# A change to a kernel

A Trainium2 kernel in raw Bass. Each change is traced through the code before it is run; then its result is given, and at the end why.

## The inputs

From the reference program:

~~~python
D_MODEL = 1024
BATCH = 1
SEQ = 512
DEPTH = 2
N_MEM = 256
NORM_EPS = 1e-6
A_HEAD_DIM = 64
A_WIDTH = D_MODEL // 2
A_HEADS = A_WIDTH // A_HEAD_DIM
A_DECAY_LORA = 64
A_ICLR_LORA = 64
A_GATE_LORA = 128
A_COLS = 3 * A_WIDTH + A_DECAY_LORA + A_ICLR_LORA + A_GATE_LORA
A_GN_EPS = 64e-5
B_HEAD_DIM = 64
B_WIDTH = D_MODEL // 2
B_HEADS = B_WIDTH // B_HEAD_DIM
B_COLS = 4 * B_WIDTH
RET_CHUNK = 128
ROPE_BASE = 10000.0
HYB_COLS = A_COLS + B_COLS
C_HEAD_DIM = 64
C_V_DIM = 2 * C_HEAD_DIM
C_HEADS = D_MODEL // C_V_DIM
Q_BLOCK = 128
REL_BUCKETS = 32
REL_MAX_DIST = 128
X_HEADS = 4
X_HEAD_DIM = D_MODEL // X_HEADS
D_FF = 4 * D_MODEL
N_EVEN = (DEPTH + 1) // 2
N_ODD = DEPTH // 2
MEM_LEN = 256
EPS = 1e-6
NEG_INF = -1e30
FORCE_SCORE = 1e4
POOL_WIDTH = D_MODEL // 2
POOL_WINDOWS = (2, 4, 8, 16)
POOL_GROUPS = len(POOL_WINDOWS)
POOL_GROUP_DIM = POOL_WIDTH // POOL_GROUPS
DN_WIDTH = D_MODEL - POOL_WIDTH
DN_HEAD_DIM = 128
DN_HEADS = DN_WIDTH // DN_HEAD_DIM
def setup_inputs(seed=0):
    out = dict(first_inputs(seed))
    for name, value in second_inputs(seed + 1).items():
        if name != "x":
            out[name + "_2"] = value
    return out
def setup_inputs(seed=0):
    import zlib
    import numpy as np
    out = dict(_drawn_inputs(seed))
    spreads = {}
    factors = {'mem_norm_w': 8.0,
     'norm_cross_w': 8.0,
     'rwkv_w2': 5.689,
     'rwkv_ln_w': 6.351,
     'rwkv_ln_b': 4.937,
     'ret_ln_w': 5.169,
     'diff_lq1': 5.17,
     'diff_lq2': 8.0,
     'diff_ln_w': 6.114,
     'a_o_norm_2': 3.269,
     'c_ln_2': 3.265,
     'c_pe_k_2': 8.0,
     'c_pe_v_2': 2.906,
     'xa_ln_2': 8.0,
     'xa_mem_ln_2': 6.455}
    for name, (base, spread) in spreads.items():
        noise = np.random.default_rng([zlib.crc32(name.encode()), seed]).standard_normal(out[name].shape)
        drawn = base * np.exp(spread * noise) if base else spread * noise
        out[name] = jnp.asarray(drawn.astype(out[name].dtype))
    for name, factor in factors.items():
        out[name] = (out[name] * factor).astype(out[name].dtype)
    return out
~~~

## The kernel

This version passes the check below. Parts that the changes do not touch are left out, as marked.

~~~python
from contextlib import ExitStack, contextmanager
from functools import partial
import math
import numpy as np
import concourse.bass as bass
from concourse import mybir
F32 = mybir.dt.float32
F32R = mybir.dt.float32r
ACT = mybir.ActivationFunctionType
ALU = mybir.AluOpType
AX = mybir.AxisListType
P = 128
D = 1024
T = 512
M = 256
KD = D // P
NT = T // P
NM = M // P
FF = 4 * D
HALF = D // 2
EPS = 1e-6
# ... lines 22 to 27 left out
NSA_HEADS, NSA_GROUPS, HD = 16, 4, 64
# ... lines 29 to 31 left out
def columns(name, layer, c0, c1, pad=0):
# ... lines 33 to 74 left out
        for _, _, _, nk, _, _, padded in blocks:
# ... lines 76 to 84 left out
    out, at = {}, 0
# ... lines 86 to 89 left out
def constants():
    i = np.arange(P)
    same = lambda n: (i[:, None] // n) == (i[None, :] // n)
    c = {"masks": np.stack([np.eye(P), np.ones((P, P)), same(64)], 1)}
    row, col = (i % CH)[:, None], np.arange(CH)[None, :]
# ... lines 95 to 104 left out
    swap = np.zeros((P, P))
# ... lines 106 to 110 left out
    xi = np.exp(((t % P) + 1)[None, None, :] * lg[head][:, :, None])
    zeta = np.exp((P - 1 - i)[:, None] * np.repeat(lg, 64)[None, :])
# ... lines 113 to 121 left out
    tok = (P * np.arange(NT)[None, :] + i[:, None])[:, :, None]
# ... lines 123 to 142 left out
class Signal:
    def __init__(self, sem):
        self.sem, self.total, self.base = sem, 0, 0
    def up(self, n=1, times=1):
        self.total += n * times
        return n
    def at(self, n):
        return self.base + n
class Core:
    def __init__(self, nc, ctx, dram):
        self.nc, self.ctx, self.dram = nc, ctx, dram
        self.signals, self.uses = {}, {}
        self.where, _ = place_blocks(weight_plan())
        self.blocks = [b for stage_blocks in self.where.values() for b in stage_blocks]
        self.vec_at, nvec = vector_plan()
        sb = lambda name, shape, dt=F32: ctx.enter_context(nc.sbuf_tensor(name, shape, dt))
        self.ps = ctx.enter_context(nc.psum_tensor("ps", [P, 8, 512], F32))
        self.hT = sb("hT", [P, KD, T])
# ... lines 161 to 167 left out
        self.ident = self.masks[:, 0, :]
        self.ones = self.masks[:, 1, :]
        self.head_ones = self.masks[:, 2, :]
        self.before = self.tri[:, 0, :]
# ... lines 172 to 180 left out
    def counter(self, name):
        if name not in self.signals:
            self.signals[name] = Signal(self.ctx.enter_context(self.nc.semaphore(name)))
        return self.signals[name]
    def v(self, name, col=0):
        at = self.vec_at[name][0] + col
        return self.vec[:, at:at + 1]
    @contextmanager
    def memory(self):
        with ExitStack() as ctx:
            def sb(name, shape, dt=F32):
                self.uses[name] = self.uses.get(name, 0) + 1
                name = name if self.uses[name] == 1 else f"{name}_{self.uses[name]}"
                return ctx.enter_context(self.nc.sbuf_tensor(name, shape, dt))
            yield sb
    def begin(self, name):
        s = self.counter(name)
        s.base = s.total
        return s
    @contextmanager
    def stage(self, *names):
        signals = [self.begin(n) for n in names]
        with self.nc.Block() as block:
            yield (block, *signals)
    def link(self, eng, ins, done):
        ins.then_inc(done.sem, done.up())
        eng.wait_ge(done.sem, done.total)
    def load_block(self, sp, b, source=None, width=None, at=None):
# ... lines 209 to 232 left out
def bc(ap, axis, n):
    shape = list(ap.shape)
    return ap.unsqueeze(axis).broadcast_to(shape[:axis] + [n] + shape[axis:])
class Tables:
    def __init__(self, c, signal, *loads):
        self.c, self.loads = c, loads
        self.landed = c.begin(signal)
# ... lines 240 to 242 left out
    def wait(self, eng):
        eng.wait_ge(self.landed.sem, self.landed.at(16 * len(self.loads)))
def linear(c, name, x_hi, x_lo, n_tok, forms, act_evac=None, dve_evac=None, norm=None, side=None, tables=None, beside=None):
    blocks = c.where[name]
    shapes, tile = [], 0
    for (b, _, width), form in zip(blocks, forms):
# ... lines 249 to 253 left out
    for _, _, t0, n in shapes:
# ... lines 255 to 263 left out
        for i, part in enumerate(parts):
# ... lines 265 to 267 left out
    with c.stage("linear_tile_taken", "linear_tile_scaled") as (block, taken, scaled):
# ... lines 269 to 272 left out
            def _(sp):
                side.load(sp)
            @block.gpsimd
            def _(pool):
                side.lo_parts(pool)
# ... lines 278 to 286 left out
        def _(pe):
            for i, ((b, _, _), (form, w, t0, n)) in enumerate(zip(blocks, shapes)):
# ... lines 289 to 291 left out
                for j in range(n):
                    t = t0 + j
                    if t >= 4:
                        pe.wait_ge(taken.sem, taken.at(t - 3))
# ... lines 296 to 304 left out
                    for n_m, (a, x) in enumerate(products):
                        if norm and t == 0 and n_m % 3 == 0:
                            norm.wait_split(pe, n_m // 3)
# ... lines 308 to 315 left out
        def scale(dve, t, j, form, w):
            dve.wait_ge(c.tile_done.sem, first_tile + t + 1)
            dve.wait_ge(norm.row_ready.sem, norm.row_ready.at(1))
            if form == "T":
                ins = dve.tensor_tensor(c.ps[:, t % 4, 0:n_tok], c.ps[:, t % 4, 0:n_tok], norm.row, ALU.mult)
# ... lines 321 to 346 left out
        def _(act):
            work(act, c.make_hi, act_evac, act_side, late and (norm.late_roots, norm.late_row), None, beside and beside.act)
        @block.vector
        def _(dve):
            work(dve, c.make_lo, dve_evac, dve_side, late and (norm.late_sums, lambda dve: None), scale, beside and beside.dve)
class InverseRoots:
    def __init__(self, c, sums, dim, eps, col):
        self.c, self.sums, self.dim, self.eps = c, sums, dim, eps
        self.var, self.std, self.r, self.half, self.rstd = (col[:, i, :] for i in range(5))
        self.summed, self.var_ready, self.root_ready, self.step, self.ready = \
            (c.begin(n) for n in ("sum_ready", "var_ready", "root_ready", "root_step", "rstd_ready"))
    def root(self, act):
        act.wait_ge(self.var_ready.sem, self.var_ready.at(1))
        act.activation(self.std, self.var, ACT.Sqrt).then_inc(self.root_ready.sem, self.root_ready.up())
    def refine(self, dve):
        c, r, half, step = self.c, self.r, self.half, self.step
        dve.wait_ge(self.summed.sem, self.summed.at(1))
        c.link(dve, dve.tensor_scalar(self.var, self.sums, 1.0 / self.dim, self.eps, ALU.mult, ALU.add), self.var_ready)
        dve.wait_ge(self.root_ready.sem, self.root_ready.at(1))
        c.link(dve, dve.reciprocal(r, self.std), step)
        c.link(dve, dve.scalar_tensor_tensor(half, r, -0.5, r, ALU.mult, ALU.mult), step)
# ... lines 368 to 385 stand in the diff
        c.link(dve, dve.scalar_tensor_tensor(self.rstd, self.half, 1.5, self.r, ALU.add, ALU.mult), self.step)
class Norm:
    POOL = 3
    def __init__(self, c, src, n_tok, weight, out_hi, out_lo, buf, col, source=None, row=None):
        self.late, self.row = row is not None, row
        self.c, self.src, self.weight, self.hi, self.lo, self.buf, self.source = c, src, weight, out_hi, out_lo, buf, source
        self.n_tok, self.col = n_tok, col
    def start(self):
        c = self.c
        self.roots = InverseRoots(c, c.ps[:, 4, 0:self.n_tok // P], D, EPS, self.col)
        self.landed, self.square, self.added, self.spread, self.normed, self.hi_ready, self.lo_pool, self.lo_dve = \
            (c.begin(n) for n in ("source_landed", "square_ready", "square_added", "rstd_spread", "norm_ready", "norm_hi_ready",
                                  "norm_lo_ready_pool", "norm_lo_ready_dve"))
        self.row_ready = c.begin("norm_row_ready")
    def wait_split(self, pe, k):
        sem, n = (self.lo_pool, k + 1) if k < self.POOL else (self.lo_dve, k + 1 - self.POOL)
# ... lines 402 to 405 left out
    def squares(self, tiles, act):
        if self.source is not None and tiles[0] == 0:
            act.wait_ge(self.landed.sem, self.landed.at(16))
        for k in tiles:
            if self.late:
                self.wait_split(act, k)
            act.activation(self.buf[:, k, 0:self.n_tok], self.src[:, k, :], ACT.Square).then_inc(self.square.sem, self.square.up())
    def add_squares(self, tiles, dve):
        first = self.buf[:, 0, 0:self.n_tok]
        for k in tiles[tiles[0] == 0:]:
            dve.wait_ge(self.square.sem, self.square.at(k + 1))
            self.c.link(dve, dve.tensor_tensor(first, first, self.buf[:, k, 0:self.n_tok], ALU.add), self.added)
    def sums(self, pe):
# ... lines 419 to 421 left out
        mm.then_inc(self.roots.summed.sem, self.roots.summed.up())
    def spread_roots(self, pe):
        pe.wait_ge(self.roots.ready.sem, self.roots.ready.at(1))
# ... lines 425 to 427 left out
    def lo_part(self, eng, k, done):
        eng.wait_ge(self.hi_ready.sem, self.hi_ready.at(k + 1))
        eng.tensor_tensor(self.lo[:, k, :], self.buf[:, k, 0:self.n_tok], self.hi[:, k, :].bitcast(F32), ALU.subtract).then_inc(done.sem, done.up())
    def apply(self, tiles, dve):
# ... lines 432 to 434 left out
        for k in tiles:
# ... lines 436 to 438 left out
            else:
                ins = dve.scalar_tensor_tensor(dst, self.src[:, k, :], self.weight(k), self.c.ps[:, 5, 0:self.n_tok], ALU.mult, ALU.mult)
            ins.then_inc(self.normed.sem, self.normed.up())
# ... lines 442 to 445 left out
    def hi_parts(self, tiles, act):
        for k in tiles:
            act.wait_ge(self.normed.sem, self.normed.at(k + 1))
            act.activation(self.hi[:, k, :], self.buf[:, k, 0:self.n_tok], ACT.Copy).then_inc(self.hi_ready.sem, self.hi_ready.up())
# ... lines 450 to 455 left out
    def late_row(self, act):
        act.wait_ge(self.spread.sem, self.spread.at(1))
        act.activation(self.row, self.c.ps[:, 5, 0:self.n_tok], ACT.Copy).then_inc(self.row_ready.sem, self.row_ready.up())
# ... lines 459 to 466 left out
    def emit(self, block, first=None):
# ... lines 468 to 470 left out
        def _(sp):
            self.load(sp)
# ... lines 473 to 482 left out
        def _(dve):
            if not self.late:
                self.add_squares(range(KD), dve)
                self.roots.refine(dve)
            self.apply(range(KD), dve)
        if not self.late:
            @block.tensor
            def _(pe):
                self.sums(pe)
                self.spread_roots(pe)
        @block.gpsimd
        def _(pool):
            if first:
                c.make_lo(pool, first[0], first[2])
            if not in_place:
                self.lo_parts(pool)
def add_to_residual(c):
    def evac(dve, t, psum, done):
        dve.tensor_tensor(c.hT[:, t, :], c.hT[:, t, :], psum, ALU.add).then_inc(done.sem, done.up())
    return evac
class Split:
    late = False
    def __init__(self, c, src, hi, lo):
        self.c, self.src, self.hi, self.lo = c, src, hi, lo
    def wait_split(self, pe, k):
        pe.wait_ge(self.lo_ready[k % 2].sem, self.lo_ready[k % 2].at(k // 2 + 1))
    def emit(self, block, first=None):
        hi_ready, *self.lo_ready = (self.c.begin(n) for n in ("split_hi_ready", "split_lo_ready_dve", "split_lo_ready_pool"))
        @block.scalar
        def _(act):
            for k in range(KD):
                act.activation(self.hi[:, k, :], self.src[:, k, :], ACT.Copy).then_inc(hi_ready.sem, hi_ready.up())
# ... lines 515 to 520 left out
        def _(dve):
            lo_parts(dve, 0)
        @block.gpsimd
        def _(pool):
            lo_parts(pool, 1)
def mlp(c, name, weight):
    G = FF // 512
    blocks = c.where[name]
    b0, off0, _ = blocks[0]
    tile0 = c.tile_done.total
    ends, tiles = [], 0
# ... lines 532 to 535 left out
    with c.memory() as sb:
        x_hi, x_lo = sb("mlp_x_hi", [P, KD, T], F32R), sb("mlp_x_lo", [P, KD, T], F32R)
        norm = Norm(c, c.hT, T, weight, x_hi, x_lo, sb("norm_buf", [P, KD, T]), sb("norm_col", [P, 5, NT]), row=sb("norm_row", [P, T])[:, :])
# ... lines 539 to 541 left out
        with c.stage("relu_ready", "u_ready", "u_hi_ready", "u_lo_ready", "sum_taken") as \
# ... lines 543 to 560 left out
            first = lambda f: f(0)
# ... lines 562 to 692 left out
    x_hi, x_lo = sb("x_hi", [P, KD, T], F32R), sb("x_lo", [P, KD, T], F32R)
# ... lines 694 to 819 left out
def head_norm(c, y, n, heads, dim, eps, buf, center=False, gain=None, gate=None, out=None):
    w = P // heads
    N = n * NT * heads
# ... lines 823 to 825 left out
        col = sb("head_col", [P, 5, N])
        roots = InverseRoots(c, c.ps[:, 0, 0:N], dim, eps, col)
# ... lines 828 to 850 left out
        def _(act):
            for j in range(n):
                if center:
                    act.wait_ge(centered.sem, centered.at(j + 1))
                act.activation(buf[:, j, :], y[:, j, :], ACT.Square).then_inc(square.sem, square.up())
# ... lines 856 to 863 left out
        def _(act):
            roots.root(act)
# ... lines 866 to 881 left out
    H, lam_init = 8, 0.8 - 0.6 * math.exp(-0.3)
    with c.memory() as sb:
        o = sb("d_o", [P, H, T])
        gain = sb("d_gain", [P, 1])
# ... lines 886 to 911 left out
        self.c, self.bias, self.neg_lam, self.gain, self.H, self.lam_init = c, bias, neg_lam, gain, H, lam_init
        self.bucket, self.table, self.rows, self.flip = sb("d_bucket", [33, T + P]), sb("d_table", [33, H]), sb("d_rows", [H, T + P]), sb("d_flip", [P, P])
# ... lines 914 to 1048 left out
        def _(pool):
            for n, (i, h) in enumerate(units):
                x = prob[n % 3][:, 0, 0:P * (i + 1)]
                pool.wait_ge(attn_ready.sem, attn_ready.at(n + 1))
                pool.tensor_scalar(x, x, inv[:, n % 3, 0:1], 1.0, ALU.mult, ALU.mult).then_inc(scaled.sem, scaled.up())
# ... lines 1054 to 1093 left out
        def _(pe):
            for p in range(NT):
                for j in range(4):
                    mm = pe.transpose(c.ps[:, p, P * j:P * j + P], src[:, j, P * p:P * p + P], c.ident)
                mm.then_inc(turned.sem, turned.up())
        @block.scalar
        def _(act):
            for p in range(NT):
                act.wait_ge(turned.sem, turned.at(p + 1))
                act.activation(dst[:, p, :], c.ps[:, p, :], ACT.Copy).then_inc(taken.sem, taken.up())
# ... lines 1104 to 1106 left out
    halves = (slice(0, 64), slice(64, 128))
    ready_after = lambda n: 2 * U + 2 * min(n, steps - U) + max(n - steps + U, 0)
    part = lambda ap, b, s: ap.rearrange("p i (n s m) -> p i n s m", s=2, m=1 << b)[:, :, :, s, :]
# ... lines 1110 to 1198 left out
        tables = Tables(c, "lora_landed", (lora[:, :], "rwkv_lora"), (g2[:, :], "rwkv_g2"))
# ... lines 1200 to 1205 left out
                def _(dve):
                    dve.memset(pad[:, :, 0:1], 0.0).then_inc(edge_set.sem, edge_set.up())
# ... lines 1208 to 1235 left out
            def _(pe):
                for j in range(4):
                    pe.matmul(c.ps[:, j, :], g2[:, P * j:P * j + P], gd, start=True, stop=True).then_inc(gate_ready.sem, gate_ready.up())
# ... lines 1239 to 1250 left out
def rwkv_prepare(c, sh, r, k, v, gd, a, kk, lw, tok_b, tok_k, tok_v, chunk_decay, tables, cum, e, lora, sb):
# ... lines 1252 to 1254 left out
    with c.stage("tanh_ready", "lora_done", "sigmoid_ready") as (block, tanh_ready, lora_done, sigmoid_ready):
        @block.sync
        def _(sp):
            head_tables.issue(sp)
# ... lines 1259 to 1267 left out
        def _(pe):
            tables.wait(pe)
            pe.wait_ge(tanh_ready.sem, tanh_ready.at(1))
            for j in range(4):
                cols = slice(P * j, P * j + P)
                pe.matmul(c.ps[:, j, :], lora[0:64, cols], sh[0:64, 12, :], start=True, stop=True).then_inc(lora_done.sem, lora_done.up())
                pe.matmul(c.ps[:, 4 + j, :], lora[64:128, cols], sh[64:128, 12, :], start=True, stop=True).then_inc(lora_done.sem, lora_done.up())
    var, std, r0, half, inv = (e_rows[:, i, :] for i in range(5))
# ... lines 1276 to 1342 left out
        def _(pe):
            for j in range(4):
                pe.wait_ge(bonus.sem, bonus.at(j + 1))
                pe.matmul(c.ps[:, j, :], c.head_ones, e[:, j, :], start=True, stop=True).then_inc(summed.sem, summed.up())
# ... lines 1347 to 1359 left out
        def _(pool):
            for j in range(4):
                pool.tensor_tensor(a[:, j, :], a[:, j, :], kk[:, j, :], ALU.mult).then_inc(ab_ready.sem, ab_ready.up())
# ... lines 1363 to 1365 left out
        def _(dve):
            dve.tensor_tensor(lw[:, :, :], k[:, :, :], e[:, :, :], ALU.mult).then_inc(step.sem, step.up())
# ... lines 1368 to 1370 left out
        def _(act):
            act.activation(e[:, :, :], cum[:, :, :], ACT.Exp, scale=-1.0).then_inc(exp_ready.sem, exp_ready.up())
        @block.vector
        def _(dve):
            dve.wait_ge(exp_ready.sem, exp_ready.at(1))
            dve.tensor_tensor(a[:, :, :], a[:, :, :], e[:, :, :], ALU.mult).then_inc(step.sem, step.up())
            dve.tensor_tensor(k[:, :, :], k[:, :, :], e[:, :, :], ALU.mult).then_inc(step.sem, step.up())
    turn(c, kk, lw)
def rwkv_chunks(c, sb, r, k, a, kk, tok_a, tok_b, tok_k, tok_v, chunk_decay, work, spare):
    H = 8
# ... lines 1381 to 1384 left out
    state = spare.rearrange("p (i j v) -> p i j v", i=2, v=CH)
    decayed = work[:, 0:4 * CH].rearrange("p (j v) -> p j v", v=CH)
    heads = [(4 * (h % 2) + h // 2, h // 2, slice(64 * (h % 2), 64 * (h % 2) + 64), slice(64 * h, 64 * h + 64)) for h in range(H)]
    halves = (slice(0, 64), slice(64, 128))
    by_half = lambda ap: ap.rearrange("p (j s v) -> p s j v", s=2, v=CH)
    kinds = ((a, kk, c.before, aT), (k, kk, c.before, akT), (a, r, c.neg_upto, rbT), (k, r, c.upto, rkT))
    def multiply(pe, n, done, masked):
        left, right, _, _ = kinds[n // NT]
        if n >= 2:
            pe.wait_ge(masked.sem, masked.at(n - 1))
        for h, j, rows, _ in heads:
            for i, half in enumerate(halves):
                tok = slice(P * (n % NT) + CH * i, P * (n % NT) + CH * i + CH)
# ... lines 1398 to 1400 left out
    def mask(dve, n, done, masked):
# ... lines 1402 to 1404 left out
        dve.tensor_tensor(dst, product, bc(bc(kinds[n // NT][2], 1, 4), 1, 2), ALU.mult).then_inc(masked.sem, masked.up())
# ... lines 1406 to 1409 left out
    with c.stage("z_done", "z_taken", "w_done", "w_taken", "u0_done", "u0_taken", "state_set") as \
# ... lines 1411 to 1448 left out
        def _(dve):
            dve.memset(state[:, 0, :, :], 0.0).then_inc(state_set.sem, state_set.up())
            for p in range(NT):
                dve.wait_ge(u0_done.sem, u0_done.at(p + 1))
                dve.tensor_copy(u0[p], c.ps[:, 4 + p % 2, :]).then_inc(u0_taken.sem, u0_taken.up())
    chunks = [(n, n // 2, n % 2, halves[n % 2]) for n in range(T // CH)]
    last = len(chunks) - 1
    with c.stage("ws_done", "u_ready", "delta_done", "decayed", "state_ready", "carried_done", "y_done", "carried_taken", "y_ready") as \
            (block, ws_done, u_ready, delta_done, decay_done, state_ready, carried_done, y_done, carried_taken, y_ready):
        @block.tensor
        def _(pe):
            def own_update(n):
                _, p, i, half = chunks[n]
                for h, j, rows, cols in heads:
                    pe.matmul(c.ps[rows, 2 + n % 2, CH * j:CH * j + CH], tok_k[half, p, cols], tok_v[half, p, cols], start=j == 0, stop=False,
                              skip_group_check=True)
            own_update(0)
            for n, p, i, half in chunks:
                s = state[:, i, :, :]
                tok = slice(P * p + CH * i, P * p + CH * i + CH)
                if n:
                    pe.wait_ge(state_ready.sem, state_ready.at(n))
# ... lines 1471 to 1479 left out
                if n < last:
                    for h, j, rows, cols in heads:
                        mm = pe.matmul(c.ps[rows, 2 + i, CH * j:CH * j + CH], tok_b[half, p, cols], u[i][half, cols], start=False, stop=True,
                                       skip_group_check=True)
# ... lines 1484 to 1492 left out
        def _(act):
            for n, p, i, half in chunks:
                act.wait_ge(carried_done.sem, carried_done.at(n + 1))
                act.activation(r[:, :, CH * n:CH * n + CH], c.ps[:, 4 + i, 0:4 * CH].rearrange("p (j t) -> p j t", t=CH), ACT.Copy) \
                   .then_inc(carried_taken.sem, carried_taken.up())
        @block.vector
        def _(dve):
            def take_y(n):
# ... lines 1501 to 1504 left out
                dve.tensor_tensor(out, out, c.ps[:, 6 + i, 0:4 * CH].rearrange("p (j t) -> p j t", t=CH), ALU.add).then_inc(y_ready.sem, y_ready.up())
            for n, p, i, half in chunks:
                if n < last:
                    if n:
                        dve.wait_ge(state_ready.sem, state_ready.at(n))
                    dve.tensor_tensor(decayed, state[:, i, :, :], bc(chunk_decay[:, :, n], 2, CH), ALU.mult).then_inc(decay_done.sem, decay_done.up())
                dve.wait_ge(ws_done.sem, ws_done.at(n + 1))
                if n >= 2:
                    dve.wait_ge(y_done.sem, y_done.at(n - 1))
                dve.tensor_tensor(by_half(u[i][half, :]), c.ps[half, 0:2, 0:4 * CH].rearrange("p s (j v) -> p s j v", v=CH), by_half(u0[p][half, :]), ALU.add) \
                   .then_inc(u_ready.sem, u_ready.up())
                if n < last:
                    dve.wait_ge(delta_done.sem, delta_done.at(n + 1))
                    dve.wait_ge(decay_done.sem, decay_done.at(n + 1))
                    if n >= 1:
                        dve.wait_ge(carried_done.sem, carried_done.at(n))
                    dve.tensor_tensor(state[:, 1 - i, :, :], decayed, c.ps[:, 2 + i, 0:4 * CH].rearrange("p (j v) -> p j v", v=CH), ALU.add) \
                       .then_inc(state_ready.sem, state_ready.up())
# ... lines 1523 to 1528 stand in the diff
        q, k, gate, v = (sb(n, [P, 4, T]) for n in ("t_q", "t_k", "t_gate", "t_v"))
        rotary, swap = sb("t_rotary", [P, 2, T]), sb("t_swap", [P, P])
# ... lines 1531 to 1536 stand in the diff
                if t < 4:
                    ins = act.activation(q[:, t, :], psum, ACT.Copy, scale=HD ** -0.5)
                elif t < 8:
                    ins = act.activation(k[:, t - 4, :], psum, ACT.Copy)
                elif t < 16:
                    b, i = divmod(t - 8, NT)
                    ins = act.activation(v[:, i, 256 * b:256 * b + 256], psum[:, 0:256], ACT.Copy)
# ... lines 1544 to 1638 stand in the diff
    with c.memory() as sb:
        u = sb("p_u", [P, 4, PAD + T])
        with c.memory() as sb2:
            def evac(act, t, psum, done):
                act.activation(u[:, t, PAD:PAD + T], psum, ACT.Copy).then_inc(done.sem, done.up())
            linear(c, "pool", x_hi, x_lo, T, ["T"] * 2, act_evac=evac,
                   norm=Norm(c, c.hT, T, lambda k: c.v("a_ln_2", k), x_hi, x_lo, y, sb2("norm_col", [P, 5, NT])))
        s1, s2 = sb("p_s1", [P, 4, PAD + T]), sb("p_s2", [P, 4, PAD + T])
        x = sb("p_x", [P, 4, T])
        inv, edge = sb("p_inv", [P, 4, PAD]), sb("p_edge", [P, 4, PAD])
        w = sb("p_w", [P, 4, P])
        with c.stage("tables_landed", "step", "x_ready", "y_done", "scaled") as (block, landed, step, x_ready, y_done, scaled):
            @block.sync
            def _(sp):
                sp.dma_start(inv[:, :, :], c.dram["pool_inv"]).then_inc(landed.sem, landed.up(16))
                sp.dma_start(w[:, :, :], c.dram["pool_w"]).then_inc(landed.sem, landed.up(16))
                sp.wait_ge(landed.sem, landed.at(32))
            @block.vector
            def _(dve):
                for s in (u, s1, s2):
                    ins = dve.memset(s[:, :, 0:PAD], 0.0)
                c.link(dve, ins, step)
                for g, (src, dst) in enumerate(((u, s1), (s1, s2), (s2, s1), (s1, s2))):
                    n = 1 << g
                    c.link(dve, dve.tensor_tensor(dst[:, g:4, PAD:PAD + T], src[:, g:4, PAD:PAD + T], src[:, g:4, PAD - n:PAD + T - n], ALU.add), step)
# ... lines 1664 to 1677 left out
            def _(act):
                for g in range(4):
                    act.wait_ge(y_done.sem, y_done.at(g + 1))
                    act.activation(y_pool[:, g, :], c.ps[:, g, :], ACT.Copy, scale=c.v("a_pool_scale_2", g)).then_inc(scaled.sem, scaled.up())
def pool_delta_mixer(c, y):
    H, W = 4, 4
    y_dn = y[:, 4:8, :]
    with c.memory() as sb:
        gate = sb("g_gate", [P, H, T])
# ... lines 1687 to 1689 left out
        with c.memory() as sb2:
            x_hi, x_lo = sb2("g_x_hi", [P, KD, T], F32R), sb2("g_x_lo", [P, KD, T], F32R)
# ... lines 1692 to 1695 left out
                def _(dve):
                    dve.memset(pad[:, :, 0:W - 1], 0.0).then_inc(edge_set.sem, edge_set.up())
            tap, silu = c.begin("tap_done"), c.begin("silu_done")
            def evac(act, t, psum, done):
                if t < 12:
                    act.activation(pad[:, t, W - 1:W - 1 + T], psum, ACT.Copy).then_inc(done.sem, done.up())
                elif t < 16:
                    act.activation(gate[:, t - 12, :], psum, ACT.Silu).then_inc(done.sem, done.up())
# ... lines 1704 to 1708 left out
            def convolve(dve, t, psum, done):
                if t < 12:
                    dve.wait_ge(done.sem, done.at(t + 1))
                    for j in range(W):
# ... lines 1713 to 1715 left out
                        else:
                            ins = dve.scalar_tensor_tensor(qkv[:, t, :], pad[:, t, j:j + T], w, qkv[:, t, :], ALU.mult, ALU.add)
# ... lines 1718 to 1730 left out
        def multiply(pe, n, done, masked):
            if n >= 4:
                pe.wait_ge(masked.sem, masked.at(n - 3))
            for m in range(4):
                tok = slice(P * (n % NT) + CH * (m // 2), P * (n % NT) + CH * (m // 2) + CH)
# ... lines 1736 to 1750 left out
def delta_prepare(c, sb, ab, q, k, v, kb, d, d_before, tok_w, tok_v, tok_k, chunk_decay):
    H = 4
# ... lines 1753 to 1760 left out
        def _(sp):
            sp.dma_start(pick[:, :, :], c.dram["pick_row"]).then_inc(landed.sem, landed.up(16))
            sp.dma_start(ab_consts[:, :], c.dram["delta_consts"]).then_inc(landed.sem, landed.up(16))
            sp.wait_ge(landed.sem, landed.at(32))
# ... lines 1765 to 1819 left out
        def _(act):
            act.activation(chunk_decay[:, :, :], gb[:, :, CH - 1:T:CH], ACT.Exp)
            act.activation(e[:, :, :], gb[:, :, :], ACT.Exp).then_inc(exp_ready.sem, exp_ready.up())
            act.wait_ge(diff_ready.sem, diff_ready.at(3))
            act.activation(d[:, :, :], d[:, :, :], ACT.Exp).then_inc(exp_ready.sem, exp_ready.up())
# ... lines 1825 to 1841 left out
        def _(act):
            act.wait_ge(shifted.sem, shifted.at(H))
            act.activation(v[:, :, :], v[:, :, :], ACT.Exp).then_inc(exp_ready.sem, exp_ready.up())
# ... lines 1845 to 1847 left out
        def _(dve):
            dve.tensor_tensor(v[:, :, :], q[:, :, :], e[:, :, :], ALU.mult).then_inc(q_decayed.sem, q_decayed.up())
def turn_by_head(c, src, dst):
    with c.stage("turned", "turned_taken") as (block, turned, taken):
        @block.tensor
        def _(pe):
            for p in range(NT):
                for m in range(4):
                    tok = slice(P * p + CH * (m // 2), P * p + CH * (m // 2) + CH)
# ... lines 1857 to 1860 left out
        def _(act):
            for p in range(NT):
                act.wait_ge(turned.sem, turned.at(p + 1))
                act.activation(dst[:, p, :], c.ps[:, p, :], ACT.Copy).then_inc(taken.sem, taken.up())
def delta_chunks(c, sb, work, q, tT, attnT, u0, wT, tok_w, tok_v, tok_k, chunk_decay, o_buf, gate, y):
    H = 4
    halves = (slice(0, 64), slice(64, 128))
    state, decayed, new = work[:, 0:2, :], work[:, 2, :], work[:, 3, 0:2 * P]
# ... lines 1869 to 1891 left out
        def _(dve):
            for p in range(NT):
                dve.wait_ge(u0_done.sem, u0_done.at(p + 1))
                dve.tensor_copy(u0[:, p, :], c.ps[:, p % 2, :]).then_inc(u0_taken.sem, u0_taken.up())
    o = o_buf.rearrange("p h t -> p (h t)").rearrange("p (n v) -> p n v", v=2 * P)
    square, sums, col = sb("g_square", [P, 2, P]), sb("g_sums", [P, 2 * T // CH]), sb("g_o_col", [P, 5, 2 * T // CH])
    with c.stage("ws_done", "new_ready", "delta_done", "decayed", "state_ready", "carried_done", "o_done", "o_taken", "o_normed",
# ... lines 1899 to 1902 left out
        HALF_RUN = 4
        by_run = lambda b: slice(2 * HALF_RUN * b, 2 * HALF_RUN * (b + 1))
        roots = [TokenRoots(c, f"delta{b}", sums[:, by_run(b)], P, EPS, [col[:, k, by_run(b)] for k in range(5)]) for b in range(2)]
        pairs = [(hh, g) for hh in range(2) for g in range(2)]
        head = lambda hh, g: slice(P * (2 * g + hh), P * (2 * g + hh) + P)
        at = lambda hh: slice(P * hh, P * hh + P)
# ... lines 1909 to 1956 left out
            def variance(b):
                dve.wait_ge(o_taken.sem, o_taken.at(HALF_RUN * (b + 1)))
                roots[b].variance(dve)
            def normalise(b):
                roots[b].refine(dve)
                part = o[:, HALF_RUN * b:HALF_RUN * (b + 1), :].rearrange("p n v -> p (n v)").rearrange("p (m v) -> p m v", v=P)
                dve.tensor_tensor(part, part, bc(roots[b].rstd, 2, P), ALU.mult).then_inc(normed.sem, normed.up())
# ... lines 1964 to 2011 left out
                def _(dve):
                    dve.memset(kvc[:, NSA_GROUPS, :], 0.0).then_inc(cleared.sem, cleared.up())
# ... lines 2014 to 2053 left out
        def _(sp):
            bias_table.issue(sp)
# ... lines 2056 to 2091 left out
    H, HH = NSA_HEADS, NSA_HEADS // 2
# ... lines 2093 to 2164 left out
    at = lambda s, m: slice(2 * m + s, 2 * m + s + 1)
# ... lines 2166 to 2289 left out
        Norm(c, c.hT, T, weight, None, None, sb("norm_buf", [P, KD, T]), sb("norm_col", [P, 5, NT])).emit(block)
# ... lines 2291 to 2325 left out
        for step in steps[stop] if isinstance(stop, slice) else steps[:stop]:
# ... lines 2327 to 2329 left out
            def _(sp):
                sp.dma_start(dram["out"], c.hT[:, :, :]).then_inc(stored.sem, stored.up(16))
                sp.wait_ge(stored.sem, stored.at(16))
# ... lines 2333 to 2335 left out
        for name, layer, row, nk, col, n, padded in blocks:
# ... lines 2337 to 2342 left out
    cols = []
# ... lines 2344 to 2351 left out
    tiles = lambda a: np.ascontiguousarray(a[0].T.reshape(KD, P, -1).transpose(1, 0, 2))
# ... lines 2353 to 2386 left out
~~~

## The check

Each version is built for the chip and then run in the instruction-level simulator with its race detector on. The run must end, and the outputs must be finite and agree with the reference within bounds. A version can fail by a data race, a semaphore race, a deadlock, NaN or inf, wrong values, a read of memory that it has not written, or a refusal by the build. The simulator fills memory that was never written with NaN and refuses most reads of bytes that still belong to an earlier tile.

## Change 1, to the kernel above

~~~diff
--- before.py
+++ after.py
@@ -368,18 +368,19 @@
         c.link(dve, dve.tensor_tensor(half, half, self.var, ALU.mult), step)
         dve.scalar_tensor_tensor(self.rstd, half, 1.5, r, ALU.add, ALU.mult).then_inc(self.ready.sem, self.ready.up())
 class TokenRoots:
-    def __init__(self, c, name, sums, dim, eps, col):
-        self.c, self.sums, self.dim, self.eps = c, sums, dim, eps
+    def __init__(self, c, name, sums, dim, eps, col, turn=0):
+        self.c, self.sums, self.dim, self.eps, self.turn = c, sums, dim, eps, turn
         self.var, self.std, self.r, self.half, self.rstd = col
-        self.var_ready, self.root_ready, self.step = (c.begin(f"{name}_{part}") for part in ("var_ready", "root_ready", "root_step"))
+        open_signal = c.counter if turn else c.begin
+        self.var_ready, self.root_ready, self.step = (open_signal(f"{name}_{part}") for part in ("var_ready", "root_ready", "root_step"))
     def variance(self, dve):
         dve.tensor_scalar(self.var, self.sums, 1.0 / self.dim, self.eps, ALU.mult, ALU.add).then_inc(self.var_ready.sem, self.var_ready.up())
     def root(self, act):
-        act.wait_ge(self.var_ready.sem, self.var_ready.at(1))
+        act.wait_ge(self.var_ready.sem, self.var_ready.at(self.turn + 1))
         act.activation(self.std, self.var, ACT.Sqrt).then_inc(self.root_ready.sem, self.root_ready.up())
     def refine(self, dve):
         c = self.c
-        dve.wait_ge(self.root_ready.sem, self.root_ready.at(1))
+        dve.wait_ge(self.root_ready.sem, self.root_ready.at(self.turn + 1))
         c.link(dve, dve.reciprocal(self.r, self.std), self.step)
         c.link(dve, dve.scalar_tensor_tensor(self.half, self.r, -0.5, self.r, ALU.mult, ALU.mult), self.step)
         c.link(dve, dve.tensor_tensor(self.half, self.half, self.var, ALU.mult), self.step)
@@ -1523,6 +1524,51 @@
                 if n:
                     take_y(n - 1)
             take_y(last)
+class Rotary:
+    def __init__(self, c, tables, q, k, rotary, swap, xi, zeta, other, kz, qx):
+        self.c, self.tables, self.q, self.k, self.rotary, self.swap, self.xi, self.zeta = c, tables, q, k, rotary, swap, xi, zeta
+        self.other, self.kz, self.qx = other, kz, qx
+        self.swapped, self.part, self.rotated, self.turned, self.kz_ready = (c.begin(n) for n in ("swapped", "sin_part", "rotated", "turned", "kz_ready"))
+    def sp(self, sp, i):
+        pass
+    def act(self, act, i):
+        pass
+    def pe(self, pe, i):
+        c, taken = self.c, self.c.signals["linear_tile_taken"]
+        if i in (2, 4):
+            x, first = (self.q, 0) if i == 2 else (self.k, 4)
+            if i == 2:
+                self.tables.wait(pe)
+            pe.wait_ge(taken.sem, taken.at(first + 4))
+            for j in range(4):
+                if first:
+                    pe.wait_ge(self.part.sem, self.part.at(2 * j + 2))
+                pe.matmul(c.ps[:, 4 + j, :], self.swap[:, :], x[:, j, :], start=True, stop=True).then_inc(self.swapped.sem, self.swapped.up())
+        elif i == 6:
+            pe.wait_ge(self.rotated.sem, self.rotated.at(8))
+            for p in range(NT):
+                for j in range(4):
+                    mm = pe.transpose(c.ps[:, 4 + p, P * j:P * j + P], self.k[:, j, P * p:P * p + P], c.ident)
+                mm.then_inc(self.turned.sem, self.turned.up())
+    def rotate(self, dve, n):
+        c, x = self.c, self.q[:, n, :] if n < 4 else self.k[:, n - 4, :]
+        dve.wait_ge(self.swapped.sem, self.swapped.at(n + 1))
+        if n >= 2:
+            dve.wait_ge(self.rotated.sem, self.rotated.at(n - 1))
+        dve.tensor_tensor(self.other[:, n % 2, :], c.ps[:, 4 + n % 4, :], self.rotary[:, 1, :], ALU.mult).then_inc(self.part.sem, self.part.up())
+        c.link(dve, dve.tensor_tensor(x, x, self.rotary[:, 0, :], ALU.mult), self.part)
+        dve.tensor_tensor(x, x, self.other[:, n % 2, :], ALU.add).then_inc(self.rotated.sem, self.rotated.up())
+    def dve(self, dve, i):
+        if i == 3:
+            self.tables.wait(dve)
+        for n in {3: (0, 1), 4: (2, 3), 5: (4, 5), 6: (6, 7)}.get(i, ()):
+            self.rotate(dve, n)
+        if i == 7:
+            dve.wait_ge(self.rotated.sem, self.rotated.at(8))
+            dve.tensor_tensor(self.qx[:, :, :], self.q[:, :, :], self.xi[:, :, :], ALU.mult).then_inc(self.kz_ready.sem, self.kz_ready.up())
+            for p in range(NT):
+                dve.wait_ge(self.turned.sem, self.turned.at(p + 1))
+                dve.tensor_tensor(self.kz[:, p, :], self.c.ps[:, 4 + p, :], self.zeta[:, :], ALU.mult).then_inc(self.kz_ready.sem, self.kz_ready.up())
 def retention_mixer(c, y_b):
     H = 8
     with c.memory() as sb:
@@ -1531,6 +1577,8 @@
         dmat, xi, zeta, decay = sb("t_dmat", [P, H, P]), sb("t_xi", [P, 4, T]), sb("t_zeta", [P, HALF]), sb("t_decay", [P, 4])
         tables = Tables(c, "ret_tables_landed", (rotary[:, :, :], "rotary"), (swap[:, :], "swap"), (dmat[:, :, :], "ret_dmat"),
                         (xi[:, :, :], "ret_xi"), (zeta[:, :], "ret_zeta"), (decay[:, :], "ret_decay"))
+        buf = sb("norm_buf", [P, KD, T])
+        kz, qx = buf[:, 0:4, :], buf[:, 4:8, :]
         with c.memory() as sb2:
             x_hi, x_lo = sb2("t_x_hi", [P, KD, T], F32R), sb2("t_x_lo", [P, KD, T], F32R)
             def evac(act, t, psum, done):
@@ -1544,95 +1592,126 @@
                 else:
                     ins = act.activation(gate[:, t - 16, :], psum, ACT.Silu)
                 ins.then_inc(done.sem, done.up())
-            linear(c, "ret", x_hi, x_lo, T, ["T"] * 4 + ["N"] * 2 + ["T"] * 2, act_evac=evac, tables=tables,
-                   norm=Norm(c, c.hT, T, lambda kt: c.v("norm_mix_w", kt), x_hi, x_lo, sb2("norm_buf", [P, KD, T]), sb2("norm_col", [P, 5, NT]), row=sb2("norm_row", [P, T])[:, :]))
-        other = sb("t_other", [P, 8, T])
-        kz, qx = sb("t_kz", [P, NT, HALF]), sb("t_qx", [P, 4, T])
-        with c.stage("swapped", "sin_part", "cos_part", "rotated", "turned", "kz_ready", "qx_ready") as \
-                (block, swapped, sin_part, cos_part, rotated, turned, kz_ready, qx_ready):
+            rotation = Rotary(c, tables, q, k, rotary, swap, xi, zeta, y_b[:, 0:2, :], kz, qx)
+            linear(c, "ret", x_hi, x_lo, T, ["T"] * 4 + ["N"] * 2 + ["T"] * 2, act_evac=evac, tables=tables, beside=rotation,
+                   norm=Norm(c, c.hT, T, lambda kt: c.v("norm_mix_w", kt), x_hi, x_lo, buf, sb2("norm_col", [P, 5, NT]), row=sb2("norm_row", [P, T])[:, :]))
+        o, square = sb("t_o", [P, NT, T]), sb("t_square", [P, 2, T])
+        state, faded = sb("t_state", [P, NT - 1, 4, P]), sb("t_faded", [P, 4, P])
+        weighted = [sb(f"t_weighted{i}", [P, H, P]) for i in range(2)]
+        sums, col = sb("t_sums", [P, NT, H]), sb("t_col", [P, NT, 5, H])
+        heads = [(4 * (h % 2) + h // 2, h // 2, slice(64 * (h % 2), 64 * (h % 2) + 64), slice(64 * h, 64 * h + 64)) for h in range(H)]
+        halves = [slice(0, 64), slice(64, 128)]
+        by_head = lambda ap: ap.rearrange("p (h d) -> p h d", d=HD)
+        with c.stage("scores_done", "weighted", "update_done", "faded", "state_ready", "state_set", "o_done", "square_ready", "sum_ready", "normed", "turned", "gated") as \
+                (block, scores, weights_ready, update_done, fading, state_ready, state_set, o_done, square_ready, summed, normed, turned, gated):
+            roots = [TokenRoots(c, "ret", sums[:, p, :], HD, EPS, [col[:, p, n, :] for n in range(5)], turn=p) for p in range(NT)]
             @block.tensor
             def _(pe):
-                tables.wait(pe)
-                for n in range(8):
-                    x = q[:, n, :] if n < 4 else k[:, n - 4, :]
-                    pe.matmul(c.ps[:, n, :], swap[:, :], x, start=True, stop=True).then_inc(swapped.sem, swapped.up())
+                def score(p):
+                    tok = slice(P * p, P * p + P)
+                    for h, j, rows, _ in heads:
+                        mm = pe.matmul(c.ps[:, 2 * (p % 2) + h // 4, P * (h % 4):P * (h % 4) + P], k[rows, j, tok], q[rows, j, tok], start=True, stop=True)
+                    mm.then_inc(scores.sem, scores.up())
+                def update(p):
+                    if p:
+                        pe.wait_ge(state_ready.sem, state_ready.at(2 * p))
+                    for h, j, rows, cols in heads:
+                        mm = pe.matmul(c.ps[rows, 6, HD * j:HD * j + HD], kz[:, p, cols], v[:, p, cols], start=True, stop=True)
+                    mm.then_inc(update_done.sem, update_done.up())
+                def output(p):
+                    tok = slice(P * p, P * p + P)
+                    pe.wait_ge(weights_ready.sem, weights_ready.at(2 * p + 2))
+                    if p:
+                        pe.wait_ge(state_ready.sem, state_ready.at(2 * p))
+                    if p >= 2:
+                        pe.wait_ge(normed.sem, normed.at(p - 1))
+                    for j in range(4):
+                        if p:
+                            pe.matmul(c.ps[:, 4 + p % 2, P * j:P * j + P], qx[:, j, tok], state[:, p - 1, j, :], start=True, stop=False,
+                                      skip_group_check=True)
+                        for h, _, _, cols in (heads[2 * j], heads[2 * j + 1]):
+                            mm = pe.matmul(c.ps[:, 4 + p % 2, cols], weighted[p % 2][:, h, :], v[:, p, cols], start=p == 0, stop=True,
+                                           skip_group_check=True)
+                    mm.then_inc(o_done.sem, o_done.up())
+                def turn_back(p):
+                    pe.wait_ge(normed.sem, normed.at(p + 1))
+                    if p:
+                        pe.wait_ge(gated.sem, gated.at(4 * p))
+                    for j in range(4):
+                        mm = pe.transpose(c.ps[:, 7, P * j:P * j + P], o[:, p, P * j:P * j + P], c.ident)
+                    mm.then_inc(turned.sem, turned.up())
+                score(0)
+                update(0)
+                score(1)
                 for p in range(NT):
-                    pe.wait_ge(rotated.sem, rotated.at(8))
-                    for j in range(4):
-                        mm = pe.transpose(c.ps[:, p, P * j:P * j + P], k[:, j, P * p:P * p + P], c.ident)
-                    mm.then_inc(turned.sem, turned.up())
-            @block.vector
-            def _(dve):
-                tables.wait(dve)
-                for n in range(8):
-                    x = q[:, n, :] if n < 4 else k[:, n - 4, :]
-                    dve.wait_ge(swapped.sem, swapped.at(n + 1))
-                    dve.tensor_tensor(other[:, n, :], c.ps[:, n, :], rotary[:, 1, :], ALU.mult).then_inc(sin_part.sem, sin_part.up())
-                    dve.tensor_tensor(x, x, rotary[:, 0, :], ALU.mult).then_inc(cos_part.sem, cos_part.up())
-                for n in range(8):
-                    x = q[:, n, :] if n < 4 else k[:, n - 4, :]
-                    dve.wait_ge(sin_part.sem, sin_part.at(n + 1))
-                    dve.wait_ge(cos_part.sem, cos_part.at(n + 1))
-                    dve.tensor_tensor(x, x, other[:, n, :], ALU.add).then_inc(rotated.sem, rotated.up())
-                dve.wait_ge(rotated.sem, rotated.at(8))
-                dve.tensor_tensor(qx[:, :, :], q[:, :, :], xi[:, :, :], ALU.mult).then_inc(qx_ready.sem, qx_ready.up())
-                for p in range(NT):
-                    dve.wait_ge(turned.sem, turned.at(p + 1))
-                    dve.tensor_tensor(kz[:, p, :], c.ps[:, p, :], zeta[:, :], ALU.mult).then_inc(kz_ready.sem, kz_ready.up())
-        o = other[:, 0:4, :]
-        state = sb("t_state", [P, NT, 4, HD])
-        weighted = [sb(f"t_weighted{i}", [P, H, P]) for i in range(2)]
-        heads = [(4 * (h % 2) + h // 2, h // 2, slice(64 * (h % 2), 64 * (h % 2) + 64), slice(64 * h, 64 * h + 64)) for h in range(H)]
-        with c.stage("scores_done", "weighted", "update_done", "state_ready", "o_done", "o_taken") as \
-                (block, scores, weights_ready, update_done, state_ready, o_done, o_taken):
-            @block.tensor
-            def _(pe):
-                for p in range(NT):
-                    tok = slice(P * p, P * p + P)
-                    if p >= 1:
-                        pe.wait_ge(weights_ready.sem, weights_ready.at(2 * p))
-                    for h, j, rows, _ in heads:
-                        mm = pe.matmul(c.ps[:, h // 4, P * (h % 4):P * (h % 4) + P], k[rows, j, tok], q[rows, j, tok], start=True, stop=True)
-                    mm.then_inc(scores.sem, scores.up())
-                    if p + 1 < NT:
-                        if p >= 1:
-                            pe.wait_ge(state_ready.sem, state_ready.at(4 * p + 1))
-                        for h, j, rows, cols in heads:
-                            mm = pe.matmul(c.ps[rows, 2, HD * j:HD * j + HD], kz[:, p, cols], v[:, p, cols], start=True, stop=True)
-                        mm.then_inc(update_done.sem, update_done.up())
-                    pe.wait_ge(weights_ready.sem, weights_ready.at(2 * p + 2))
-                    pe.wait_ge(state_ready.sem, state_ready.at(4 * p + 1))
-                    if p >= 2:
-                        pe.wait_ge(o_taken.sem, o_taken.at(p - 1))
-                    for h, j, rows, cols in heads:
-                        out = c.ps[rows, 4 + p % 2, P * j:P * j + P]
-                        pe.matmul(out, v[:, p, cols], weighted[p % 2][:, h, :], start=True, stop=False)
-                        mm = pe.matmul(out, state[rows, p, j, :], qx[rows, j, tok], start=False, stop=True)
-                    mm.then_inc(o_done.sem, o_done.up())
+                    output(p)
+                    if p + 2 < NT:
+                        update(p + 1)
+                        score(p + 2)
+                    if p:
+                        turn_back(p - 1)
+                turn_back(NT - 1)
+            @block.gpsimd
+            def _(pool):
+                pool.memset(state[:, :, :, :], 0.0).then_inc(state_set.sem, state_set.up())
             @block.scalar
             def _(act):
                 for p in range(NT):
                     act.wait_ge(o_done.sem, o_done.at(p + 1))
-                    act.activation(o[:, :, P * p:P * p + P], c.ps[:, 4 + p % 2, :].rearrange("p (j t) -> p j t", t=P), ACT.Copy) \
-                       .then_inc(o_taken.sem, o_taken.up())
+                    if p >= 2:
+                        act.wait_ge(summed.sem, summed.at(p - 1))
+                    act.activation(square[:, p % 2, :], c.ps[:, 4 + p % 2, :], ACT.Square).then_inc(square_ready.sem, square_ready.up())
+                    roots[p].root(act)
             @block.vector
             def _(dve):
-                dve.memset(state[:, 0, :, :], 0.0).then_inc(state_ready.sem, state_ready.up())
-                for p in range(NT):
+                def weigh(p):
                     dve.wait_ge(scores.sem, scores.at(p + 1))
                     if p >= 2:
                         dve.wait_ge(o_done.sem, o_done.at(p - 1))
                     for b in range(2):
-                        dve.tensor_tensor(weighted[p % 2][:, 4 * b:4 * b + 4, :], c.ps[:, b, :].rearrange("p (i t) -> p i t", t=P),
+                        dve.tensor_tensor(weighted[p % 2][:, 4 * b:4 * b + 4, :], c.ps[:, 2 * (p % 2) + b, :].rearrange("p (i t) -> p i t", t=P),
                                           dmat[:, 4 * b:4 * b + 4, :], ALU.mult).then_inc(weights_ready.sem, weights_ready.up())
-                    if p + 1 < NT:
-                        dve.wait_ge(update_done.sem, update_done.at(p + 1))
-                        dve.wait_ge(state_ready.sem, state_ready.at(4 * p + 1))
-                        for j in range(4):
-                            dve.scalar_tensor_tensor(state[:, p + 1, j, :], state[:, p, j, :], decay[:, j:j + 1],
-                                                     c.ps[:, 2, HD * j:HD * j + HD], ALU.mult, ALU.add) \
-                               .then_inc(state_ready.sem, state_ready.up())
-        head_norm(c, o, 4, 2, 64, EPS, other[:, 4:8, :], gain=lambda j: c.v("ret_ln_w", j), gate=gate, out=y_b)
+                def next_state(p):
+                    if p:
+                        dve.wait_ge(state_ready.sem, state_ready.at(2 * p))
+                        c.link(dve, dve.tensor_tensor(faded[:, :, :], state[:, p - 1, :, :], bc(decay[:, :], 2, P), ALU.mult), fading)
+                    else:
+                        dve.wait_ge(state_set.sem, state_set.at(1))
+                    dve.wait_ge(update_done.sem, update_done.at(p + 1))
+                    for half in halves:
+                        new = c.ps[half, 6, 0:4 * HD].rearrange("p (j e) -> p j e", e=HD)
+                        if p:
+                            ins = dve.tensor_tensor(state[half, p, :, half], faded[half, :, half], new, ALU.add)
+                        else:
+                            ins = dve.tensor_copy(state[half, 0, :, half], new)
+                        ins.then_inc(state_ready.sem, state_ready.up())
+                def sum_squares(p):
+                    dve.wait_ge(square_ready.sem, square_ready.at(p + 1))
+                    dve.tensor_reduce(sums[:, p, :], by_head(square[:, p % 2, :]), AX.X, ALU.add).then_inc(summed.sem, summed.up())
+                    dve.wait_ge(summed.sem, summed.at(p + 1))
+                    roots[p].variance(dve)
+                def normalise(p):
+                    roots[p].refine(dve)
+                    dve.tensor_tensor(by_head(o[:, p, :]), by_head(c.ps[:, 4 + p % 2, :]), bc(roots[p].rstd, 2, HD), ALU.mult).then_inc(normed.sem, normed.up())
+                def gate_part(p):
+                    tok = slice(P * p, P * p + P)
+                    dve.wait_ge(turned.sem, turned.at(p + 1))
+                    for j in range(4):
+                        dve.scalar_tensor_tensor(y_b[:, j, tok], c.ps[:, 7, P * j:P * j + P], c.v("ret_ln_w", j), gate[:, j, tok], ALU.mult, ALU.mult) \
+                           .then_inc(gated.sem, gated.up())
+                weigh(0)
+                next_state(0)
+                weigh(1)
+                for p in range(NT):
+                    sum_squares(p)
+                    if p + 2 < NT:
+                        next_state(p + 1)
+                    normalise(p)
+                    if p + 2 < NT:
+                        weigh(p + 2)
+                    if p:
+                        gate_part(p - 1)
+                gate_part(NT - 1)
 def pool_mixer(c, y, x_hi, x_lo):
     PAD = 16
     y_pool = y[:, 0:4, :]
~~~

### Trace

1. Hunks in order.
 - `TokenRoots`: gains `turn`. Turn 0 rebases its three signals; later turns reuse them through `c.counter` and wait for `turn + 1`.
 - `Rotary`: new, runs beside `linear`. It uses PSUM banks 4-7, q, k, two slots of `other`, kz, qx and five signals.
 - `retention_mixer`, set-up: `norm_buf` moves to the outer scope, and kz and qx become its halves. `other` becomes `y_b[:, 0:2, :]`.
 - `retention_mixer`, main stage: scores in banks 0-3, outputs in 4-5, update in 6, turn-back in 7. There is a block-diagonal `state` of 3 slots, and the norm is done per token tile.

2. `TokenRoots`. The four roots are built in order p=0..3 before any increment. Turn 0 sets base = total, and turns 1-3 see the same base. DVE raises `var_ready` once per tile and ACT waits for p+1; `root_ready` mirrors this. `step` waits on its running total, raised by DVE alone. The `delta{b}` users keep turn 0, so `at(1)` is unchanged for them.

3. Do banks 4 and 5 still hold norm data when the swap matmuls start? Sums sit in bank 4, the spread in bank 5. `pe(2)` waits `taken.at(4)`. Tile 0 is evacuated only after `scale`, which waits `norm.row_ready`, raised by the ACT copy of bank 5; that follows the spread, hence the roots read from bank 4. Both reads precede the swap.

4. q tiles and taken counts. The forms are four T blocks of two tiles (0-3 q, 4-7 k), two N blocks of four (8-15), then gate 16-19. `taken.at(4)` covers q and `taken.at(8)` covers k, as the evac branches `t < 4` and `t < 8` say. DVE sees the ACT writes through PE's wait and then `swapped`.

5. Reuse in `rotate`. Each n raises `part` twice, so after n it stands at 2n+2.
 - For k, bank 4+j is rewritten after `part.at(2*j+2)`, past the sine read for n=j.
 - x is overwritten after `swapped.at(n+1)`, so the swap matmul has read it.
 - The link waits 2n+2, so both products exist before the add.
 - Slot n%2 of `other`: at n=2 the wait is rotated 1, so n=0 has finished; at n=7 it is rotated 6, covering n=5.

6. Can the side work deadlock? `pe(4)` needs `part` 8, made by `dve(4)`; `dve(3)` and `dve(4)` need swapped 1-4 from `pe(2)`. `dve(5)` and `dve(6)` need swapped 5-8 from `pe(4)`; `pe(6)` needs rotated 8 from `dve(6)`; `dve(7)` needs turned 4 from `pe(6)`. The dependencies are acyclic by themselves. They could close if `linear` called `pe(4)` before block 4's matmuls and `dve(4)` after scaling that block. Those calls, and the place where SP issues the tables, are in left-out lines; no printed line shows such an order.

7. kz and qx over `norm_buf`. In late mode squares are put into buf, added into `buf[:, 0]`, and read by the sums matmul. All of this precedes `row_ready`, and DVE waited for that in `scale` long before `dve(7)`. The hi and lo readers precede the squares through `wait_split`. k transposes overwrite banks 4-7 after `rotated.at(8)`, past the last sine reads; kz reads bank 4+p after turned p+1. The writes of kz and qx are safe.

8. Tables: `decay` and `dmat` are read by DVE in the main stage; DVE waited all six loads (96) at i=3. PE waited before using swap.

9. Scores. `score` has no wait of its own. `score(2)` rewrites banks 0,1 after `output(0)` waited weights 2, which are the two reads of `weigh(0)`. `score(3)` follows weights 4. Row tiles at 0 and 64 go to different banks, since `h // 4` separates even from odd heads. `weigh(2)` waits o_done 1 before reusing `weighted[0]`.

10. Update and state. `update(1)` waits state_ready 2, `update(2)` waits 4, so bank 6 has been read. `next_state(0)` waits the Pool memset and copies the diagonal blocks; `next_state(1)` reads state[0] after state_ready 2 and links faded; `next_state(2)` waits 4, which also frees faded. Off-diagonal blocks stay zero. `output(3)` reads state[2] after state_ready 6, within three slots.

11. Output accumulation. For p=0 each head is one start-and-stop matmul on its own 64 columns. For p≥1, `qx` starts over 128 columns, then two heads add onto its halves. The start for j=1 clears the bank's bits, but j=0 is already complete: the Trainium skill's PSUM page says bits are cleared and data kept. Groups never interleave. With a stationary `weighted` of [k, q], the result is [token, feature], as the norm expects.

12. Banks 4/5 between ACT and DVE. ACT squares bank 4+p%2; DVE normalises from it after root_ready, which follows that square through summed and var_ready. `output(2)` waits normed 1 and `output(3)` normed 2. `square[p % 2]` is rewritten after summed p-1: p=2 waits 1, p=3 waits 2. No same-bank overlap remains.

13. Turn back. `turn_back(p)` waits normed p+1 and gated 4p; `gate_part(p)` raises four. For p=3 this is normed 4, gated 12. The transpose returns [feature, token], multiplied by `ret_ln_w` and gate as `head_norm` was told to do, with dim 64 and EPS the same.

14. Main-stage progress. PE: score0, update0, score1, output0, update1, score2, output1, update2, score3, turn0, output2, turn1, output3, turn2, turn3. DVE needs square 1 after output0, update_done 2 and scores 3 in trip 0; update_done 3, scores 4 and turned 1 in trip 1. In trip 3 it needs square 4, after output3, which waits normed 2, state 6 and weights 8, all issued by trip 1. Then turned 3 and 4 follow. No cycle.

15. Operands and space. `next_state`, `normalise` and `gate_part` each have one PSUM input; Pool touches only SBUF. In KiB, the later phase drops 44 (other 16, kz 8, qx 8, state 4, weighted 8) and holds 44 (buf 16, o 8, square 4, state 6, faded 2, weighted 8) plus small columns. The linear phase is level. The scratch in `y_b` is written before it is read, and later all of y_b is rewritten.

16. Weighing. The riskiest new access is the swap matmul into banks 4 and 5 during `linear`, closed by `taken.at(first + 4)` behind `norm.row_ready`; next is kz over `norm_buf`, closed by the same chain. The residual risk is the hidden placement of the side calls and table issue. The forecast is a pass.

Verdict before the run: it passes the check (chance of passing: 82 in 100).

### Result

The version passed the check. It also gave the right result on a Trainium2 chip.

## Why change 1 passed

A near version failed with a data race:

~~~text
PsumBankConflict: PSUM bank conflict (core 0): PE WRITE(ps) and the earlier PE WRITE(ps) both use PSUM bank 5, partitions 0-31, and nothing orders them: the earlier instruction is PE instruction #2822 and engine PE is only synchronized with PE instructions through #2796. PSUM collision: two Tensor Engine matmuls from different row tiles (stationary operands at SBUF partitions 0 and 64, tiling mode 64x128) write the same PSUM bank quadrant (partitions 0-127 and 0-127) without ordering. The PE array runs different row tiles of one tiling mode concurrently; on trn2 this is NRT error 1004 (PSUM_COLLISION) at 4 or more fp32 columns per matmul and silently wrong sums at 1-2 columns.
[cut]
~~~

From that version to this one (the hunks that bear on the fault; one other is left out):

~~~diff
--- before.py
+++ after.py
@@ -1597,11 +1597,12 @@
                    norm=Norm(c, c.hT, T, lambda kt: c.v("norm_mix_w", kt), x_hi, x_lo, buf, sb2("norm_col", [P, 5, NT]), row=sb2("norm_row", [P, T])[:, :]))
         o, square = sb("t_o", [P, NT, T]), sb("t_square", [P, 2, T])
-        state, faded = sb("t_state", [P, NT, 4, HD]), sb("t_faded", [P, 4, HD])
+        state, faded = sb("t_state", [P, NT - 1, 4, P]), sb("t_faded", [P, 4, P])
         weighted = [sb(f"t_weighted{i}", [P, H, P]) for i in range(2)]
         sums, col = sb("t_sums", [P, NT, H]), sb("t_col", [P, NT, 5, H])
         heads = [(4 * (h % 2) + h // 2, h // 2, slice(64 * (h % 2), 64 * (h % 2) + 64), slice(64 * h, 64 * h + 64)) for h in range(H)]
+        halves = [slice(0, 64), slice(64, 128)]
         by_head = lambda ap: ap.rearrange("p (h d) -> p h d", d=HD)
-        with c.stage("scores_done", "weighted", "update_done", "faded", "state_ready", "o_done", "square_ready", "sum_ready", "normed", "turned", "gated") as \
-                (block, scores, weights_ready, update_done, fading, state_ready, o_done, square_ready, summed, normed, turned, gated):
+        with c.stage("scores_done", "weighted", "update_done", "faded", "state_ready", "state_set", "o_done", "square_ready", "sum_ready", "normed", "turned", "gated") as \
+                (block, scores, weights_ready, update_done, fading, state_ready, state_set, o_done, square_ready, summed, normed, turned, gated):
             roots = [TokenRoots(c, "ret", sums[:, p, :], HD, EPS, [col[:, p, n, :] for n in range(5)], turn=p) for p in range(NT)]
             @block.tensor
@@ -1622,12 +1623,14 @@
                     pe.wait_ge(weights_ready.sem, weights_ready.at(2 * p + 2))
                     if p:
-                        pe.wait_ge(state_ready.sem, state_ready.at(p))
+                        pe.wait_ge(state_ready.sem, state_ready.at(2 * p))
                     if p >= 2:
                         pe.wait_ge(normed.sem, normed.at(p - 1))
-                    for h, j, rows, cols in heads:
-                        out = c.ps[:, 4 + p % 2, cols]
-                        mm = pe.matmul(out, weighted[p % 2][:, h, :], v[:, p, cols], start=True, stop=p == 0)
+                    for j in range(4):
                         if p:
-                            mm = pe.matmul(out, qx[rows, j, tok], state[rows, p, j, :], start=False, stop=True)
+                            pe.matmul(c.ps[:, 4 + p % 2, P * j:P * j + P], qx[:, j, tok], state[:, p - 1, j, :], start=True, stop=False,
+                                      skip_group_check=True)
+                        for h, _, _, cols in (heads[2 * j], heads[2 * j + 1]):
+                            mm = pe.matmul(c.ps[:, 4 + p % 2, cols], weighted[p % 2][:, h, :], v[:, p, cols], start=p == 0, stop=True,
+                                           skip_group_check=True)
                     mm.then_inc(o_done.sem, o_done.up())
                 def turn_back(p):
@@ -1649,4 +1652,7 @@
                         turn_back(p - 1)
                 turn_back(NT - 1)
+            @block.gpsimd
+            def _(pool):
+                pool.memset(state[:, :, :, :], 0.0).then_inc(state_set.sem, state_set.up())
             @block.scalar
             def _(act):
@@ -1667,14 +1673,17 @@
                                           dmat[:, 4 * b:4 * b + 4, :], ALU.mult).then_inc(weights_ready.sem, weights_ready.up())
                 def next_state(p):
-                    new = c.ps[:, 6, 0:4 * HD].rearrange("p (j e) -> p j e", e=HD)
                     if p:
-                        dve.wait_ge(state_ready.sem, state_ready.at(p))
-                        c.link(dve, dve.tensor_tensor(faded[:, :, :], state[:, p, :, :], bc(decay[:, :], 2, HD), ALU.mult), fading)
+                        dve.wait_ge(state_ready.sem, state_ready.at(2 * p))
+                        c.link(dve, dve.tensor_tensor(faded[:, :, :], state[:, p - 1, :, :], bc(decay[:, :], 2, P), ALU.mult), fading)
+                    else:
+                        dve.wait_ge(state_set.sem, state_set.at(1))
                     dve.wait_ge(update_done.sem, update_done.at(p + 1))
-                    if p:
-                        ins = dve.tensor_tensor(state[:, p + 1, :, :], faded[:, :, :], new, ALU.add)
-                    else:
-                        ins = dve.tensor_copy(state[:, 1, :, :], new)
-                    ins.then_inc(state_ready.sem, state_ready.up())
+                    for half in halves:
+                        new = c.ps[half, 6, 0:4 * HD].rearrange("p (j e) -> p j e", e=HD)
+                        if p:
+                            ins = dve.tensor_tensor(state[half, p, :, half], faded[half, :, half], new, ALU.add)
+                        else:
+                            ins = dve.tensor_copy(state[half, 0, :, half], new)
+                        ins.then_inc(state_ready.sem, state_ready.up())
                 def sum_squares(p):
                     dve.wait_ge(square_ready.sem, square_ready.at(p + 1))
~~~

The easiest place to break is `output(p)`, where the carried state is added to the chunk's own sums in one bank. In the near version each head did `pe.matmul(out, qx[rows, j, tok], state[rows, p, j, :], ...)`, with `rows` starting at partition 0 or 64. The heads of both row tiles wrote the same bank `4 + p % 2`, over all 128 output partitions.

The message names PE against PE on bank 5, stationary operands at SBUF partitions 0 and 64, mode 64x128. Bank 5 fits p=1, the first trip with a `qx` matmul. The pair is likely the first two heads' `qx` matmuls. Disjoint columns do not help, nor did the full-height matmul between them.

This version uses `qx[:, j, tok]` with `state[:, p - 1, j, :]`, so both heads share one full-height contraction and no row tile exists there. The result stays right because the Pool memset zeroes `state`, `next_state` fills only `state[half, p, :, half]`, and DVE waits `state_set` first.

The deciding rule, from both the message and the Trainium skill's PSUM page, is that different row tiles of one tiling mode must not write one bank and quadrant unordered; that page reports error 1004 or silently wrong sums. The near version on a chip: not run. The scores keep 64-row operands, but `h // 4` puts the two row tiles in separate banks.

The trace in hindsight. The forecast was right. It rested on step 16's whole picture, with steps 10 and 11 carrying the rewritten output. Step 9 tested row tiles for the scores only; step 11 settled the accumulation bits for `qx` but never asked whether its contraction spans all 128 rows, the very point on which the near version failed. Step 10's "Off-diagonal blocks stay zero" supplies half of that reason. Step 6 left the placement of the `pe` and `dve` side calls, and the table issue, to left-out lines; the run ending without deadlock settles that doubt for this version.

To carry over. When matmuls that contract over 64-partition halves are made to share a PSUM bank, check the start partition of each stationary operand: row tiles 0 and 64 of one tiling mode writing one bank and quadrant need a cure, for example ordering, a separate bank or quadrant, or one full-height contraction with a zero-padded block-diagonal operand.
